# A change to a kernel

A Trainium2 kernel in raw Bass. Each change is traced through the code before it is run; then its result is given, and at the end why.

## The inputs

From the reference program:

~~~python
D_MODEL = 1024
BATCH = 1
SEQ = 1024
DEPTH = 2
N_HEADS = 16
HEAD_DIM = 64
ROPE_THETA = 10000.0
RMS_EPS = 1e-6
NEG_INF = -1e30
BIG = 1e30
NSA_KV_GROUPS = 2
CMP_BLOCK = 32
CMP_STRIDE = 16
CMP_HIDDEN = 256
SEL_BLOCK = 64
SEL_TOP_N = 16
WINDOW = 512
NSA_Q_BLOCK = 32
DSA_KV_RANK = 256
IDX_HEADS = 8
IDX_DIM = 64
DSA_TOP_K_MAX = 256
DSA_Q_BLOCK = 128
D_FF = 2816
CONV_WIDTH = 3
NSA_Q_W = N_HEADS * HEAD_DIM
NSA_KV_W = NSA_KV_GROUPS * HEAD_DIM
NSA_IN_W = NSA_Q_W + 6 * NSA_KV_W + 3 * N_HEADS
DSA_IN_W = N_HEADS * HEAD_DIM + DSA_KV_RANK + IDX_HEADS * IDX_DIM + IDX_DIM + IDX_HEADS
N_NSA = (DEPTH + 1) // 2
N_DSA = DEPTH // 2
kernel_name = "hybrid_nsa_dsa_convffn_trunk"
_drawn_inputs = setup_inputs
def setup_inputs(seed: int = 0) -> dict:
    key = jax.random.key(seed)
    ks = jax.random.split(key, 20)
    dh = HEAD_DIM
    def nrm(k, shape, scale):
        return jax.random.normal(k, shape, dtype=jnp.float32) * scale
    return {
        "x": nrm(ks[0], (BATCH, SEQ, D_MODEL), 1.0),
        "norm_g": 1.0 + nrm(ks[1], (DEPTH, 4, D_MODEL), 0.02),
        "nsa_w_in": nrm(ks[2], (N_NSA, D_MODEL, NSA_IN_W), D_MODEL ** -0.5),
        "nsa_cmp_pe_k": nrm(ks[3], (N_NSA, CMP_BLOCK, dh), 0.1),
        "nsa_cmp_w1_k": nrm(ks[4], (N_NSA, CMP_BLOCK * dh, CMP_HIDDEN), (CMP_BLOCK * dh) ** -0.5),
        "nsa_cmp_w2_k": nrm(ks[5], (N_NSA, CMP_HIDDEN, dh), CMP_HIDDEN ** -0.5),
        "nsa_cmp_pe_v": nrm(ks[6], (N_NSA, CMP_BLOCK, dh), 0.1),
        "nsa_cmp_w1_v": nrm(ks[7], (N_NSA, CMP_BLOCK * dh, CMP_HIDDEN), (CMP_BLOCK * dh) ** -0.5),
        "nsa_cmp_w2_v": nrm(ks[8], (N_NSA, CMP_HIDDEN, dh), CMP_HIDDEN ** -0.5),
        "nsa_w_out": nrm(ks[9], (N_NSA, N_HEADS * dh, D_MODEL), (N_HEADS * dh) ** -0.5),
        "dsa_w_in": nrm(ks[10], (N_DSA, D_MODEL, DSA_IN_W), D_MODEL ** -0.5),
        "dsa_kv_norm": 1.0 + nrm(ks[11], (N_DSA, DSA_KV_RANK), 0.02),
        "dsa_w_uk": nrm(ks[12], (N_DSA, DSA_KV_RANK, dh), DSA_KV_RANK ** -0.5),
        "dsa_w_uv": nrm(ks[13], (N_DSA, DSA_KV_RANK, dh), DSA_KV_RANK ** -0.5),
        "dsa_w_out": nrm(ks[14], (N_DSA, N_HEADS * dh, D_MODEL), (N_HEADS * dh) ** -0.5),
        "ffn_w_up": nrm(ks[15], (DEPTH, D_MODEL, 2 * D_FF), D_MODEL ** -0.5),
        "ffn_conv_w": nrm(ks[16], (DEPTH, CONV_WIDTH, 2 * D_FF), CONV_WIDTH ** -0.5),
        "ffn_conv_b": nrm(ks[17], (DEPTH, 2 * D_FF), 0.02),
        "ffn_w_down": nrm(ks[18], (DEPTH, D_FF, D_MODEL), D_FF ** -0.5),
    }
def setup_inputs(seed=0):
    import zlib
    import numpy as np
    out = dict(_drawn_inputs(seed))
    spreads = {}
    factors = {'nsa_cmp_pe_k': 2.682, 'dsa_kv_norm': 4.97}
    for name, (base, spread) in spreads.items():
        noise = np.random.default_rng([zlib.crc32(name.encode()), seed]).standard_normal(out[name].shape)
        drawn = base * np.exp(spread * noise) if base else spread * noise
        out[name] = __import__('jax').numpy.asarray(drawn.astype(out[name].dtype))
    for name, factor in factors.items():
        out[name] = (out[name] * factor).astype(out[name].dtype)
    return out
~~~

## The kernel

This version passes the check below. Parts that the changes do not touch are left out, as marked.

~~~python
import concourse.bass as bass
from concourse import mybir
from collections import namedtuple
from contextlib import ExitStack
F32 = mybir.dt.float32
F32R = mybir.dt.float32r
BF16 = mybir.dt.bfloat16
I32 = mybir.dt.int32
I16 = mybir.dt.int16
U16 = mybir.dt.uint16
ALU = mybir.AluOpType
ACT = mybir.ActivationFunctionType
AX = mybir.AxisListType
P = 128
T = 1024
D = 1024
DT = D // P
HALF = 512
QT = T // P
NH = 16
DH = 64
PAIRS = NH // 2
# ... lines 23 to 30 left out
MASKED = -1e30
# ... lines 32 to 49 left out
        for b, (raw, split) in enumerate(slots):
# ... lines 51 to 59 left out
        for b, (raw, split) in enumerate(slots):
# ... lines 61 to 67 left out
ROUNDS = 2 * PAIRS
# ... lines 69 to 107 left out
class AttentionPlan:
# ... lines 109 to 121 left out
    def step(self, us):
# ... lines 123 to 125 left out
    def place_peaks(self):
# ... lines 127 to 136 left out
        for x, p in enumerate(self.peaks):
            if p.r == 0:
                step = -1
            else:
                us = when[x] if p.r < 3 else max(when[x], self.begin[self.ends[p.r - 3] + 1] + 5.0)
                step = max(self.step(us), seen)
# ... lines 143 to 180 left out
def trunk(nc, A, out):
    ctx = ExitStack()
    with ctx:
        def semaphore(name):
            return ctx.enter_context(nc.semaphore(name))
        def sb(name, shape, dt, scope=None):
            return (scope or ctx).enter_context(nc.sbuf_tensor(name, shape, dt))
        HH = sb("HH", [P, DT, T], F32R)
        HL = sb("HL", [P, DT, T], F32R)
        WR = sb("WR", [P, 2, T], F32)
        WH = sb("WH", [P, 3, T], F32R)
        WL = sb("WL", [P, 3, T], F32R)
        COLS = sb("COLS", [P, 98], F32)
# ... lines 194 to 204 left out
        CONV = sb("CONV", [P, 3, P], F32, scope)
# ... lines 206 to 208 left out
        for name, shape, dt in (
                ("IDB", [P, P], BF16), ("MZ", [P, 5 * P], BF16), ("CMPM", [P, QT, P], BF16),
                ("KSA", [P, 2, T], F32R), ("KSB", [P, 2, T], F32R),
                ("KWA", [P, 2, T], F32R), ("KWB", [P, 2, T], F32R),
                ("KCA", [P, 2, 3 * DH], F32R), ("KCB", [P, 2, 3 * DH], F32R),
                ("VS", [P, 2, QT, P], F32), ("VW", [P, 2, QT, P], F32), ("VC", [P, 2, P], F32),
                ("ONB", [P, P], F32), ("G4", [P, 2, 3 * NH, 4], F32)):
            N[name] = sb("n_" + name, shape, dt, scope)
        inner = ExitStack()
        for name, shape, dt in (
                ("COS", [P, 1040], F32), ("SIN", [P, 1040], F32), ("QF", [P, HALF], F32),
                ("ROT", [P, HALF], F32), ("VT", [P, 2, HALF], F32),
                ("XF", [P, 2, 4, 2, DH], F32),
                ("XH", [P, 2, 4, 2, DH], F32R), ("XL", [P, 2, 4, 2, DH], F32R),
                ("GH", [P, 2, P], F32R), ("GL", [P, 2, P], F32R),
# ... lines 224 to 234 left out
        inner = ExitStack()
# ... lines 236 to 247 left out
        for tag in ("b", "c"):
# ... lines 249 to 253 left out
            inner = ExitStack()
# ... lines 255 to 262 left out
            inner = ExitStack()
# ... lines 264 to 266 left out
        M = {}
        scope = ExitStack()
        for name, shape, dt in (
                ("IDB", [P, P], BF16), ("MZ", [P, 5 * P], BF16),
                ("KDA", [P, 1, T], F32R), ("KDB", [P, 1, T], F32R), ("V", [P, 1, QT, P], F32)):
            M[name] = sb("m_" + name, shape, dt, scope)
# ... lines 273 to 276 left out
        for name, shape, dt in (
# ... lines 278 to 285 left out
            M[name] = sb("m_" + name, shape, dt, scope)
        inner = ExitStack()
        for name, shape, dt in (
                ("COS", [P, T], F32), ("SIN", [P, T], F32), ("QS", [P, 2, 2, IQ], F32R),
                ("QF", [P, IQ], F32), ("ROT", [P, IQ], F32), ("KIH", [P, T], F32R),
                ("KIL", [P, T], F32R), ("WI", [P, QT, 8], F32), ("VT", [P, 2, HALF], F32)):
            M[name] = sb("m_" + name, shape, dt, inner)
        latents = ExitStack()
        M["C"] = sb("m_C", [P, 2, T], F32, latents)
        latents.close()
        latents = ExitStack()
        for name, shape in (("CL", [P, 2, T]), ("WKVH", [P, 2, P]), ("WKVL", [P, 2, P])):
            M[name] = sb("m_" + name, shape, F32R, latents)
        latents.close()
        ranks = ExitStack()
        for name, dt in (("HI", I16), ("LO", U16)):
            M[name] = sb("m_" + name, [P, 33, P], dt, ranks)
        ranks.close()
# ... lines 304 to 309 stand in the diff
        def bank(b):
            return PS[:, b, :]
        x_save = nc.dram_tensor("x_save", [P, DT, T], F32).ap()
# ... lines 313 to 318 stand in the diff
        out_ev = semaphore("out_ev")
        k0_mm = semaphore("k0_mm")
        c_mm = semaphore("c_mm")
        k1_mm = semaphore("k1_mm")
        i_mm = semaphore("i_mm")
        proj = semaphore("a_proj")
# ... lines 325 to 327 left out
        plans = [AttentionPlan(("full", "near", "cmp"), 0.0, [(r // 2, r % 2) for r in range(ROUNDS)]),
                 AttentionPlan(("full",), 0.08, [(r % PAIRS, r // PAIRS) for r in range(ROUNDS)])]
        def attention_weights(n, infos, first):
            infos["q"] = [plan.one((first + m) % 2, (first + m) % 3, (proj, 16 * n + 2 * m + 2))
                          for m in range(PAIRS)]
# ... lines 333 to 347 left out
        L1 = {}
# ... lines 349 to 355 left out
        def load(sp, info, src, shape=None, it=0):
            if info["raw_before"] is not None:
                sp.wait_ge(w_split, at(info["raw_before"], it) + 1)
            dst = WR[:, info["raw"], :]
            if shape:
                dst = dst.rearrange("p (k n) -> p k n", k=shape)
            sp.dma_start(dst, src).then_inc(w_raw[info["raw"]], 16)
        def split(pool, info, it=0, after=False):
            r, s = info["raw"], info["split"]
            if after:
                pool.wait_ge(w_split, info["n"])
            pool.wait_ge(w_raw[r], at(info["landed"], it))
            if info["free"] is not None:
                sem, value, step = (*info["free"], 0)[:3]
                pool.wait_ge(sem, value + step * it if step else value)
            nc.gpsimd.tensor_tensor(TOUCH[:, :], WR[:, r, 0:1], WR[:, r, 0:1], ALU.mult)
            nc.gpsimd.tensor_scalar(WH[:, s, :], WR[:, r, :], 1.0, 0.0, ALU.mult,
                                    ALU.add).then_inc(w_hi, 1)
            pool.wait_ge(w_hi, at(info["n"], it) + 1)
            nc.gpsimd.tensor_tensor(WL[:, s, :], WR[:, r, :], WH[:, s, :].bitcast(F32),
                                    ALU.subtract).then_inc(w_split, 1)
# ... lines 377 to 382 left out
        def low_split_dve(dve, info):
# ... lines 384 to 386 left out
            nc.vector.tensor_tensor(WL[:, x, :], WR[:, r, :], WH[:, x, :].bitcast(F32),
                                    ALU.subtract).then_inc(w_split, 1)
# ... lines 389 to 396 left out
        def project(dst, info, hf, k0=0, k1=DT):
# ... lines 398 to 408 left out
        consts = semaphore("consts")
# ... lines 410 to 416 left out
        n_sq, n_acc, n_sum, n_root, n_rec, n_y, n_x, n_h, n_hh, n_hl = (
            [semaphore(f"n_{what}{hf}") for hf in range(2)]
# ... lines 419 to 430 left out
        def tokens(hf):
            return slice(hf * HALF, (hf + 1) * HALF)
# ... lines 433 to 456 left out
        def root_act(act, site, kind, hf):
            act.wait_ge(n_sum[hf], pass_no(site, kind) + 1)
            nc.scalar.activation(RT[site_buf[site]][:, hf, :], bank(7), ACT.Sqrt, bias=EPSC[:, 0:1],
                                 scale=1.0 / D).then_inc(n_root[hf], 1)
# ... lines 461 to 517 left out
        def first_norm_act(act):
# ... lines 519 to 522 left out
            for hf in range(2):
                act.wait_ge(n_sum[hf], 1)
                nc.scalar.activation(RT[0][:, hf, :], bank(6 + hf), ACT.Sqrt, bias=EPSC[:, 0:1],
                                     scale=1.0 / D).then_inc(n_root[hf], 1)
# ... lines 527 to 530 left out
        def first_norm_dve(dve):
            for hf in range(2):
                reciprocal_dve(dve, 0, "pre", hf)
                for dt in range(DT):
                    nc.vector.scalar_tensor_tensor(
                        out=SQ[0][:, hf, dt, :], in0=XT[0][:, dt, tokens(hf)],
                        scalar=g_col(0, 0, dt), in1=RT[0][:, hf, :], op0=ALU.mult,
                        op1=ALU.mult).then_inc(n_h[hf], 1)
                for dt in range(DT):
                    tok = tokens(hf)
                    dve.wait_ge(n_hh[hf], dt + 1)
                    nc.vector.tensor_tensor(HL[:, dt, tok], SQ[0][:, hf, dt, :],
                                            HH[:, dt, tok].bitcast(F32),
                                            ALU.subtract).then_inc(n_hl[hf], 1)
# ... lines 545 to 551 left out
        a_rot, a_t1, a_t2, a_qf, a_qhi, a_qlo, a_ready, a_pk, a_md, a_mc, a_me, a_ex, a_pv, a_ov = (
            semaphore("a_" + x) for x in ("rot", "t1", "t2", "qf", "qhi", "qlo", "ready", "pk", "md",
                                          "mc", "me", "ex", "pv", "ov"))
        a_rc, a_rr, a_tm, a_tt, a_hh, a_hl = (
            semaphore("a_" + x) for x in ("rc", "rr", "tm", "tt", "hh", "hl"))
        a_saved = [semaphore(f"a_saved{x}") for x in range(2)]
        a_slot = [semaphore(f"a_slot{x}") for x in range(3)]
        a_chain = [semaphore(f"a_chain{x}") for x in range(3)]
        class Layer:
            def __init__(self, n, B, ns, infos, keys, group):
# ... lines 562 to 578 left out
                self.tt0 = sum(ROUNDS * (x.nb - 1) for x in before)
                self.hl0 = ROUNDS * n
                self.slot0 = [80 * n * len(range(x, ROUNDS, 3)) for x in range(3)]
                self.chain0 = [80 * sum(len(range(x, ROUNDS * p.nb, s)) for p, s in zip(before, (3, 2)))
# ... lines 583 to 587 left out
            def chained(self, rb, part):
                return self.chain0[rb % self.ns] + 80 * (rb // self.ns) + (32, 48, 80)[part]
        A0 = Layer(0, N, 3, L0, dict(full=("KSA", "KSB", "VS"), near=("KWA", "KWB", "VW")),
                   lambda m: m // 4)
        A1 = Layer(1, M, 2, L1, dict(full=("KDA", "KDB", "V")), lambda m: 0)
        def rotate_act(dst, src, scale=1.0):
            for q in range(4):
                o = 32 * (q ^ 1)
                last = nc.scalar.activation(dst[32 * q:32 * q + 32, :], src[o:o + 32, :], ACT.Copy,
                                            scale=scale)
# ... lines 598 to 604 stand in the diff
            sp.dma_start(ql_save[k], low.bitcast(F32)).then_inc(a_saved[k % 2], 16)
        def project_queries_pe(pe, a, k, b):
            if k % 2 == 0:
                pe.wait_ge(w_split, a.infos["q"][k // 2]["n"] + 1)
            project(bank(b), a.infos["q"][k // 2], k % 2).then_inc(proj, 1)
        def query_high(r, h, c0=0, w=HALF):
# ... lines 611 to 620 left out
            i = 4 * hf + p.ii
            if hf == 0:
                return 0, (i + 1) * P
            if p.kind == "full":
                return (0, HALF) if p.c == 0 else (HALF, (i - 3) * P)
            return ((i - 4) * P, HALF) if p.c == 0 else (i * P, P)
# ... lines 627 to 632 stand in the diff
                sp.wait_ge(qk, a.qk0 + a.plan.ends[r - 3] + 1)
            high = qh_save[k].rearrange("(h d) t -> d h t", h=2)
            low = ql_save[k].rearrange("(h d) t -> d h t", h=2)
            for half in range(2):
                dst = WH[64 * half:64 * half + 64, s, :].bitcast(F32).rearrange("d (h t) -> d h t", h=2)
                sp.dma_start(dst, high).then_inc(a_slot[s], 16)
            dst = WL[64:128, s, :].bitcast(F32).rearrange("d (h t) -> d h t", h=2)
            sp.dma_start(dst, low).then_inc(a_slot[s], 16)
# ... lines 641 to 679 left out
        def scores_pe(pe, a, u):
# ... lines 681 to 686 left out
            dst = PS[:, u % 3, 0:n.w]
# ... lines 688 to 719 left out
        def values_pe(pe, a, u):
# ... lines 721 to 729 left out
            else:
                if n.first and n.g >= 2:
                    pe.wait_ge(a_ov, a.ov0 + n.g - 1)
                V = B[a.keys[n.kind][2]]
# ... lines 734 to 782 left out
        def attention_act(act, a):
            plan = a.plan
            queries_saved(act, a)
            for s in range(-1, plan.steps):
# ... lines 787 to 795 left out
                for y in plan.ring_at.get(s, ()):
                    if plan.ring[y][0] == "rows":
                        rows_act(act, a, y, plan.ring[y][1])
                if s < plan.NU and plan.units[s].last:
                    evict_act(act, a, s)
                if a.n == 1 and s in LATE_MASKS:
# ... lines 802 to 807 stand in the diff
            dve.wait_ge(a_pk, a.pk0 + y + 1)
            if r >= 2 and a.plan.peaks[x - 1].r != r:
                dve.wait_ge(a_me, a.me0 + r - 1)
            col = p.h * 4 * nb + a.plan.kinds.index(p.kind) * 4 + p.ii
            if p.kind == "cmp":
                src = PS[:, 3 + y % 3, 0:4 * DH].rearrange("p (i n) -> p i n", i=4)
                mask = B["CMPM"][:, 4 * hf:4 * hf + 4, 0:DH]
                dst = B["CS"][:, p.h, :].rearrange("p (i n) -> p i n", i=4)
                if r >= 1:
                    dve.wait_ge(a_mc, a.mc0 + a.plan.extra[r - 1])
                nc.vector.tensor_tensor(dst, src, mask, ALU.add).then_inc(a_md, 1)
                dve.wait_ge(a_md, a.md0 + x + 1)
                nc.vector.tensor_reduce(B["NM"][:, r % 2, col:col + 4], dst, op=ALU.max,
# ... lines 821 to 824 left out
            dst = B["NM"][:, r % 2, col + 64 * p.c:col + 64 * p.c + 1]
            src = PS[:, 3 + y % 3, 0:w]
            if "MASK" in B and i >= 2:
                mask = mask_tile(a, i, k0 // P, w // P)
                dve.wait_ge(sem1["mask"], i - 1)
            elif hf == 0 or p.c == 1:
                mask = B["MZ"][:, 5 * P - w:5 * P]
            elif p.kind == "near":
                mask = B["MZ"][:, 0:HALF]
            else:
                nc.vector.tensor_reduce(dst, src, op=ALU.max, axis=AX.X).then_inc(a_md, 1)
# ... lines 836 to 838 left out
            nc.vector.tensor_tensor_reduce(out=B["JUNK"][:, x % 2, 0:w], in0=src, in1=mask, scale=1.0,
                                           scalar=-3e38, op0=ALU.add, op1=ALU.max,
                                           accum_out=dst).then_inc(a_md, 1)
# ... lines 842 to 848 left out
        def sums_dve(dve, a, rb):
# ... lines 850 to 859 left out
            nc.vector.tensor_tensor(R5, R4, a.B["G4"][:, hf, gate:gate + 4:3, :],
                                    ALU.mult).then_inc(a_rr, 1)
        def apply_dve(dve, a, rb):
            slot, r, b = rb % a.ns, rb // a.nb, rb % a.nb
            T, TMP = a.B["T"][:, r % 2, :], a.B["TMP"][:, :]
# ... lines 865 to 869 left out
            nc.vector.tensor_tensor(T if b == 0 else TMP, a.B["OP"][:, slot, :], a.B["RB"][:, slot, :],
                                    ALU.mult).then_inc(a_tm, 1)
            if b:
                dve.wait_ge(a_tm, a.rb0 + rb + 1)
                nc.vector.tensor_tensor(T, T, TMP, ALU.add).then_inc(a_tt, 1)
        def output_low_dve(dve, a, r):
            dve.wait_ge(a_hh, a.hl0 + r + 1)
            m, hf = a.order[r]
            dst = HL[:, m, tokens(hf)]
            nc.vector.tensor_tensor(dst, a.B["T"][:, r % 2, :],
                                    HH[:, m, tokens(hf)].bitcast(F32),
                                    ALU.subtract).then_inc(a_hl, 1)
        def attention_dve(dve, a):
            plan = a.plan
            queries_saved(dve, a)
# ... lines 885 to 896 left out
                for rb in plan.sums_at.get(s, ()):
                    sums_dve(dve, a, rb)
                for rb in plan.apply_at.get(s, ()):
                    apply_dve(dve, a, rb)
                for r in plan.low_at.get(s, ()):
                    output_low_dve(dve, a, r)
# ... lines 903 to 914 stand in the diff
                    rows_sp(sp, a, r)
                if 0 <= s < plan.NU and s == plan.closes[plan.units[s].rb]:
                    rb = plan.units[s].rb
                    slot = rb % a.ns
                    sp.wait_ge(a_ov, a.ov0 + 2 * (rb + 1))
# ... lines 920 to 936 left out
            sp.wait_ge(a_hl, a.hl0 + ROUNDS)
# ... lines 938 to 940 left out
        def outproj_pe(pe, a, n):
            for k in range(2 * DT):
                if k % DT == 0:
                    pe.wait_ge(a_hl, a.hl0 + (a.first_half if k == 0 else ROUNDS))
# ... lines 945 to 953 left out
        def outproj_act(act, a, n):
            site = 2 * n + 1
            squares, highs = {2: (0, 3), 3: (3, 6), 4: (6, 8)}, {6: (0, 4), 7: (4, 8)}
            for k in range(2 * DT):
                hf, m = k // DT, k % DT
                act.wait_ge(out_mm, 16 * n + k + 1)
                if k == 0:
                    act.wait_ge(a_hl, a.hl0 + ROUNDS)
                post_square_act(act, site, hf, m, bank(k % 4))
                nc.scalar.activation(Y[n][:, m, tokens(hf)], bank(k % 4), ACT.Copy).then_inc(out_ev, 1)
# ... lines 964 to 1000 left out
        class Ffn:
            def __init__(self, tag):
                self.up, self.dn = up_mm, down_mm
                self.zero = semaphore(tag + "_zero")
                self.ue = semaphore(tag + "_ue")
# ... lines 1006 to 1068 left out
        def up_act(act, n, g):
            gg, B = GROUPS * n + g, FF[n]
            hf = g // HALF_GROUPS
            for c in range(2):
                ch = 2 * (g % HALF_GROUPS) + c
                for vg in range(2):
# ... lines 1075 to 1088 left out
                    nc.scalar.activation(C[:, c, :], bank(t), ACT.Identity, bias=tap(n, 3, ch, vg),
                                         scale=tap(n, 2, ch, vg)).then_inc(f.ue, 1)
# ... lines 1091 to 1264 left out
        def dsa_q(m):
            return columns("dsa_w_in", m * P)
# ... lines 1267 to 1324 left out
                nc.gpsimd.tensor_tensor(rot, rot, N["SIN"][:, tokens(k % 2)],
                                        ALU.mult).then_inc(a_t2, 1)
# ... lines 1327 to 1388 left out
        def prep0_act(act):
# ... lines 1390 to 1395 left out
            for u in range(15):
                if u < 14:
# ... lines 1398 to 1430 left out
                    else:
                        act.wait_ge(S["vtr"], 3 + hf)
                        nc.scalar.activation(N["VT"][64:128, hf, :], src[64:128, :], ACT.Exp,
                                             scale=-1.0).then_inc(S["ev"], 1)
                if u >= 1 and (u - 1) // 2 in VAL_TILES:
# ... lines 1436 to 1439 left out
                    V = N["VS"] if j == 3 else N["VW"]
# ... lines 1441 to 1494 left out
        def prep0_dve(dve):
# ... lines 1496 to 1525 left out
            for u in range(15):
                if u < 14 and u // 2 in KEY_TILES:
                    j, hf = u // 2, u % 2
                    tok = slice(hf * HALF, (hf + 1) * HALF)
                    dve.wait_ge(S["consts"], 16 * 7)
                    dve.wait_ge(S["ev"], u + 1)
                    QF, ROT = N["QF"], N["ROT"]
                    link(nc.vector.tensor_tensor(QF[:, :], QF[:, :], N["COS"][:, tok], ALU.mult))
                    link(nc.vector.tensor_tensor(ROT[:, :], ROT[:, :], N["SIN"][:, tok], ALU.mult))
                    nc.vector.tensor_tensor(QF[:, :], QF[:, :], ROT[:, :], ALU.add).then_inc(S["rope"], 1)
# ... lines 1536 to 1556 left out
            for q in range(8):
# ... lines 1558 to 1567 left out
                nc.vector.tensor_tensor(N["XL"][:, q % 2, :, :, :], N["XF"][:, q % 2, :, :, :],
                                        N["XH"][:, q % 2, :, :, :].bitcast(F32),
                                        ALU.subtract).then_inc(S["xl"], 1)
            GF = N["VT"][:, 0, 0:2 * P].rearrange("p (a n) -> p a n", a=2)
            for kv in range(2):
                dve.wait_ge(S["gh"], kv + 1)
                nc.vector.tensor_tensor(N["GL"][:, :, :], GF, N["GH"][:, :, :].bitcast(F32),
                                        ALU.subtract).then_inc(S["gl"], 1)
            dve.wait_ge(S["c2ev"], 1)
            QF, ROT = (N[x][:, 0:P].rearrange("p (g n) -> p g n", g=2) for x in ("QF", "ROT"))
# ... lines 1578 to 1581 left out
            nc.vector.tensor_tensor(QF, QF, ROT, ALU.add).then_inc(S["rope"], 1)
            dve.wait_ge(S["rope"], 5)
            dve.wait_ge(S["rh"], 9)
            nc.vector.tensor_tensor(N["KCA"][64:128, :, DH:2 * DH], QF[64:128],
                                    N["KCB"][64:128, :, DH:2 * DH].bitcast(F32),
                                    ALU.subtract).then_inc(a_ready, 1)
            for k in range(ROUNDS + 1):
                if k < ROUNDS:
                    dve.wait_ge(a_rot, a.q0 + k + 1)
                    if k >= 2:
                        dve.wait_ge(a_qlo, a.q0 + k - 1)
                    nc.vector.scalar_tensor_tensor(out=N["QFQ"][:, k % 2, :], in0=bank(6 + k % 2),
                                                   scalar=0.125, in1=N["COS"][:, tokens(k % 2)],
                                                   op0=ALU.mult, op1=ALU.mult).then_inc(a_t1, 1)
                if k >= 1:
                    dve.wait_ge(a_qhi, a.q0 + k)
                    nc.vector.tensor_tensor(N["QLQ"][:, (k - 1) % 2, :], N["QFQ"][:, (k - 1) % 2, :],
                                            N["QHQ"][:, (k - 1) % 2, :].bitcast(F32),
                                            ALU.subtract).then_inc(a_qlo, 1)
                if k < ROUNDS:
                    dve.wait_ge(a_t1, a.q0 + k + 1)
                    dve.wait_ge(a_t2, a.q0 + k + 1)
                    nc.vector.tensor_tensor(N["QFQ"][:, k % 2, :], N["QFQ"][:, k % 2, :],
                                            N["ROTQ"][:, k % 2, :], ALU.add).then_inc(a_qf, 1)
            dve.wait_ge(S["gs"], 64)
            dve.sem_inc(a_ready, 1)
        prep0 = dict(sp_loads=prep0_loads, sp=prep0_sp, pool=prep0_pool, pe=prep0_pe, act=prep0_act,
                     dve=prep0_dve)
# ... lines 1610 to 1628 stand in the diff
        def index_bank():
            return PS[:, 6:8, :].rearrange("p b n -> p (b n)")[:, T - IQ:T]
        def prep1_loads(sp):
            for j, col in enumerate((1024, 1152)):
                load(sp, L1["c"][j], columns("dsa_w_in", col), DT)
        def prep1_sp(sp):
            S, a = sem1, A1
            for j, col in ((2, 1728), (3, 1736)):
                load(sp, L1["c"][j], columns("dsa_w_in", col), DT)
# ... lines 1638 to 1640 left out
            for dst, src in ((M["COS"][:, :], A["c_cos"][:, 0:T]), (M["SIN"][:, :], A["c_sin"][:, 0:T]),
                             (M["IDB"][:, :].bitcast(U16), A["c_identb"]),
                             (M["MZ"][:, 4 * P:5 * P].bitcast(U16), A["c_tri"])):
                sp.dma_start(dst, src).then_inc(S["consts"], 16)
            for n, name in enumerate(("dsa_w_uk", "dsa_w_uv")):
                sp.dma_start(M["WKVF"][:, :, DH * n:DH * n + DH],
                             A[name][0].rearrange("(a p) d -> p a d", p=P)).then_inc(S["wkv"], 16)
            for j in range(4):
# ... lines 1649 to 1690 stand in the diff
                for blk in range(4):
                    last = nc.tensor.transpose(PS[:, 4 + v % 2, blk * P:(blk + 1) * P],
                                               M["VT"][:, v % 2, blk * P:(blk + 1) * P], IDENT[:, :])
                last.then_inc(S["vtr"], 1)
            def sums():
                pe.wait_ge(S["sq"], 4)
                for hf in range(2):
                    for c in range(2):
                        last = nc.tensor.matmul(bank(6 + hf), ONES[:, :], M["R"][:, c, tokens(hf)],
                                                start=c == 0, stop=c == 1)
                    last.then_inc(S["sum"], 1)
            def queries(j):
                info = L1["i"][j]
# ... lines 1704 to 1730 left out
            for x, (j, hf) in enumerate(LATENT_UNITS):
                pe.wait_ge(w_split, L1["c"][j]["n"] + 1)
# ... lines 1733 to 1738 left out
                project(bank(x % 4), L1["c"][j], hf).then_inc(k1_mm, 1)
# ... lines 1740 to 1766 left out
            for k in range(ROUNDS):
# ... lines 1768 to 1770 left out
                if k >= 4:
                    pe.wait_ge(a_rot, A1.q0 + k - 3)
                project_queries_pe(pe, A1, k, 4 + k % 4)
        def prep1_act(act):
            S, a = sem1, A1
            QF, ROT = M["QF"], M["ROT"]
            def turn(c, src, w, scale=1.0):
                if c:
                    act.wait_ge(S["rope"], c)
                rotate_act(ROT[:, 0:w], src, scale).then_inc(S["rot"], 1)
# ... lines 1781 to 1790 left out
            def relu(j, n):
# ... lines 1792 to 1795 left out
                if x >= 2:
                    act.wait_ge(S["acc"], x - 1)
                flat = PS[:, 2 * (n % 2):2 * (n % 2) + 2, :].rearrange("p b n -> p (b n)")
                nc.scalar.activation(M["R"][:, n % 2, 0:w], flat[:, 0:w], ACT.Relu).then_inc(S["rel"], 1)
            def latent_turn(hf):
                act.wait_ge(S["kv"], hf + 1)
                act.wait_ge(S["vtr"], 2)
                nc.scalar.activation(M["VT"][:, hf, :], bank(4 + hf), ACT.Copy).then_inc(S["ev"], 1)
# ... lines 1804 to 1819 left out
            for x, (j, hf) in enumerate(LATENT_UNITS):
# ... lines 1821 to 1828 left out
                else:
                    nc.scalar.activation(M["VT"][:, hf, :], src, ACT.Copy).then_inc(S["ev"], 1)
# ... lines 1831 to 1837 left out
                if x == 6:
                    for hf in range(2):
                        act.wait_ge(S["sum"], hf + 1)
                        nc.scalar.activation(M["E1"][:, tokens(hf)], bank(6 + hf), ACT.Sqrt,
                                             bias=EPSC[:, 0:1], scale=1.0 / 256).then_inc(S["root"], 1)
# ... lines 1843 to 1870 left out
                    index_high(3, 7)
                if n == 3:
                    values(0)
                if n == 5:
                    values(1)
            for n in range(12):
# ... lines 1877 to 1887 stand in the diff
                    last = nc.scalar.activation(tile_of("MASK", i), tile_of("HI" if bit < 15 else "LO", i),
# ... lines 1889 to 1910 stand in the diff
            act.wait_ge(sem1["nonsel"], i - 1)
            nc.scalar.activation(tile_of("MASK", i), tile_of("MASK", i), ACT.Copy,
                                 scale=MASKED).then_inc(sem1["mask"], 1)
        chained1 = [0]
        def link1(dve, instruction):
            instruction.then_inc(sem1["chain"], 1)
            chained1[0] += 1
            dve.wait_ge(sem1["chain"], chained1[0])
        def threshold_bits(dve, source, bits, before):
            S, CNT, CAND, KT, PW = sem1, M["CNT"], M["CAND"], M["KT"], M["PW"]
            link1(dve, nc.vector.tensor_tensor(KT[:, :], M["KK"][:, :], M["TMUL"][:, :], ALU.mult))
            nc.vector.tensor_tensor(KT[:, :], KT[:, :], M["TCON"][:, :], ALU.add)
            nc.vector.memset(CAND[:, :], float(1 << (bits - 1)) - 0.5).then_inc(S["cand"], 1)
            dve.wait_ge(S["cand"], before + 1)
            for bit in range(bits):
                x = bits - 1 - bit
                for i in DVE_TILES:
                    nc.vector.tensor_scalar(tile_of("MASK", i), tile_of(source, i), CAND[:, i - 2:i - 1],
                                            None, ALU.is_lt, ALU.add, accum_out=CNT[:, i - 2:i - 1])
                link1(dve, nc.vector.tensor_tensor(M["CM"][:, :], CAND[:, :],
                                                   PW[:, x:x + 1].broadcast_to([P, 6]), ALU.subtract))
                dve.wait_ge(S["sgn"], before + bit + 1)
# ... lines 1933 to 1936 left out
                dst = CAND if not last else M["TA"] if source == "HI" else M["TB"]
                step = nc.vector.tensor_tensor(dst[:, :], M["CM"][:, :], M["STEP"][:, :], ALU.add)
                if last:
                    link1(dve, step)
                else:
                    step.then_inc(S["cand"], 1)
                    dve.wait_ge(S["cand"], before + bit + 2)
        def mask_dve(dve, i):
# ... lines 1945 to 1947 left out
            dve.wait_ge(sem1["signed"], 7)
# ... lines 1949 to 1956 left out
            nc.vector.scalar_tensor_tensor(out=tile_of("MASK", i), in0=Z, scalar=thr, in1=equal,
                                           op0=ALU.is_lt, op1=ALU.add).then_inc(sem1["nonsel"], 1)
            dve.wait_ge(sem1["nonsel"], i - 1)
        def prep1_dve(dve):
            S = sem1
            QF, ROT = M["QF"], M["ROT"]
            def rope(c, src, w, tok, scale=1.0):
# ... lines 1964 to 1967 left out
                nc.vector.scalar_tensor_tensor(out=QF[:, 0:w], in0=src, scalar=scale, in1=M["COS"][:, tok],
                                               op0=ALU.mult, op1=ALU.mult).then_inc(S["t1"], 1)
                link1(dve, nc.vector.tensor_tensor(ROT[:, 0:w], ROT[:, 0:w], M["SIN"][:, tok], ALU.mult))
                nc.vector.tensor_tensor(QF[:, 0:w], QF[:, 0:w], ROT[:, 0:w], ALU.add).then_inc(S["rope"], 1)
            def index_rope(j, c):
                rope(c, index_bank(), IQ, slice(T - IQ, T), 0.125)
            def index_low(j, c):
# ... lines 1975 to 1978 left out
                nc.vector.tensor_tensor(QS[0:64, j % 2, 1, :], QF[64:128, :],
                                        QS[64:128, j % 2, 1, :].bitcast(F32),
                                        ALU.subtract).then_inc(S["rl"], 1)
            def latent_low(hf):
                dve.wait_ge(S["rh"], 5 + hf)
                tok = tokens(hf)
                nc.vector.tensor_tensor(M["KDA"][64:128, 0, tok], QF[0:64, 0:HALF],
                                        M["KDA"][0:64, 0, tok].bitcast(F32),
                                        ALU.subtract).then_inc(S["rl"], 1)
            def accumulate(j, n):
# ... lines 1989 to 1991 left out
                if n % 2:
                    dve.wait_ge(S["acc"], x)
                nc.vector.scalar_tensor_tensor(
                    out=tile_of("Z", i), in0=M["R"][:, n % 2, 0:(i + 1) * P],
                    scalar=M["WI"][:, i, 2 * j + h:2 * j + h + 1], in1=tile_of("Z", i), op0=ALU.mult,
                    op1=ALU.add).then_inc(S["acc"], 1)
# ... lines 1998 to 2105 left out
            dve.sem_inc(S["signed"], 1)
# ... lines 2107 to 2216 left out
        def _(dve):
# ... lines 2218 to 2224 left out
            for n in range(4):
                dve.wait_ge(cols_tr, n + 1)
                w = (98, P, P, 96)[n]
                dst = COLS[:, :] if n == 0 else CONV[:, n - 1, 0:w]
# ... lines 2229 to 2301 left out
    tok = np.arange(T).reshape(QT, P)
# ... lines 2303 to 2315 left out
def kernel(**inputs):
# ... lines 2317 to 2320 left out
    arrays, A = {}, {}
    given = {name: np.ascontiguousarray(inputs[name]) for name in _INS}
    for name, a in {**given, **tables()}.items():
        arrays[f"in_{name}"] = a
        A[name] = nc.dram_tensor(f"in_{name}", a.shape, mybir.dt.from_np(a.dtype),
# ... lines 2326 to 2329 left out
~~~

## The check

Each version is built for the chip and then run in the instruction-level simulator with its race detector on. The run must end, and the outputs must be finite and agree with the reference within bounds. A version can fail by a data race, a semaphore race, a deadlock, NaN or inf, wrong values, a read of memory that it has not written, or a refusal by the build. The simulator fills memory that was never written with NaN and refuses most reads of bytes that still belong to an earlier tile. The race detector takes semaphore waits and drains, with what follows from them, as order. Queue order serves between TensorE's matmuls and transposes, except in the row-tile case below; on another engine it does not order a compute instruction's write after an earlier compute instruction's read, whatever the distance. It also counts as data races, when nothing orders them, two engines on one PSUM bank and 32-partition quadrant, reads included; two matmuls from different row tiles of one tiling mode into one bank and quadrant; and two Pool instructions in which different Q7 cores both read or both write the same 16 partitions, the cores being counted from each operand's start partition. A wait on an engine's compute instruction covers its earlier compute instructions. Most reads of SBUF or PSUM bytes last written under another tensor's name are refused, padding included.

## Change 1, to the kernel above

~~~diff
--- before.py
+++ after.py
@@ -304,6 +304,10 @@
         inner.close()
         inner = ExitStack()
         attention_buffers(M, "m_", 2, 1)
+        for name, shape, dt in (
+                ("LV", [P, 2, HALF], F32), ("LT", [P, 2, HALF], F32), ("LH", [P, 2, HALF], F32R),
+                ("LL", [P, 2, HALF], F32R), ("LC", [P, HALF], F32), ("LS", [P, HALF], F32)):
+            M[name] = sb("m_" + name, shape, dt, inner)
         inner.close()
         scope.close()
         PS = ctx.enter_context(nc.psum_tensor("PS", [P, 8, HALF], F32))
@@ -313,6 +317,7 @@
         gate_save = nc.dram_tensor("gate_save", [3 * NH, T], F32).ap()
         qh_save = nc.dram_tensor("qh_save", [ROUNDS, P, HALF], F32).ap()
         ql_save = nc.dram_tensor("ql_save", [ROUNDS, P, HALF], F32).ap()
+        raw_save = nc.dram_tensor("raw_save", [PAIRS, P, HALF], F32).ap()
         r_save = [nc.dram_tensor(f"r_save{n}", [3 * ROUNDS, 2, HALF], F32).ap() for n in range(2)]
         plan = WeightPlan()
         out_mm = semaphore("out_mm")
@@ -598,7 +603,9 @@
             return last
         def queries_saved(engine, a):
             for x in range(2):
-                engine.wait_ge(a_saved[x], a.saved0 + 32 * PAIRS)
+                engine.wait_ge(a_saved[x], a.saved0 + 32 * (PAIRS if a.n == 0 else PAIRS // 2))
+            if a.n == 1:
+                engine.wait_ge(sem1["turn1"], 16 * PAIRS)
         def save_queries_sp(sp, a, k, high, low):
             sp.wait_ge(a_qlo, a.q0 + k + 1)
             sp.dma_start(qh_save[k], high.bitcast(F32)).then_inc(a_saved[k % 2], 16)
@@ -627,6 +634,8 @@
         def load_queries_sp(sp, a, r):
             s = r % 3
             k = 2 * a.order[r][0] + a.order[r][1]
+            if a.n == 1:
+                sp.wait_ge(a_saved[r % 2], a.saved0 + 32 * (r // 2 + 1))
             if r < 3:
                 sp.wait_ge(proj, a.q0 + 2 * PAIRS)
             else:
@@ -802,6 +811,8 @@
                     mask_act(act, LATE_MASKS[s])
                 for r in plan.low_at.get(s, ()):
                     output_high_act(act, a, r)
+                if a.n == 1 and s in LATE_HIGHS:
+                    late_high_act(act, LATE_HIGHS[s])
         def peak_dve(dve, a, y, x):
             p = a.plan.peaks[x]
             B, r, nb, hf = a.B, p.r, a.nb, a.order[p.r][1]
@@ -903,12 +914,19 @@
         def attention_pool(pool, a):
             pool.wait_ge(proj, a.q0 + 2 * PAIRS)
             nc.gpsimd.memset(WL[0:64, :, :].bitcast(F32), 0.0).then_inc(a_ready, 1)
+            if a.n == 1:
+                for m in range(PAIRS):
+                    late_queries_pool(pool, m)
         def attention_sp(sp, a, wout, layer_no):
             plan = a.plan
             for k in range(2):
                 load(sp, a.infos["out"][k], wout(k), DT)
             queries_saved(sp, a)
             for s in range(-1, plan.steps):
+                if a.n == 1 and s in LATE_LOADS:
+                    late_load_sp(sp, LATE_LOADS[s])
+                if a.n == 1 and s in LATE_SAVES:
+                    late_save_sp(sp, LATE_SAVES[s])
                 for r in plan.loads_at.get(s, ()):
                     load_queries_sp(sp, a, r)
                 for r in plan.rows_at.get(s, ()):
@@ -1610,19 +1628,58 @@
         sem1 = {name: semaphore("k1_" + name) for name in (
             "consts", "wkv", "ev", "rope", "rh", "rl", "vtr", "vdone", "sq", "sum", "root", "cn",
             "wh", "wl", "ch", "cl", "kv", "chain", "rot", "t1", "sc", "rel",
-            "acc", "cand", "sgn", "signed", "nonsel", "mask", "turn0", "turn1")}
+            "acc", "cand", "sgn", "signed", "nonsel", "mask", "turn0", "turn1", "late0", "late1")}
         LATENT_UNITS = [(0, 0), (1, 0), (2, 0), (0, 1), (1, 1), (2, 1), (3, 0), (3, 1)]
         LATE_MASKS = {3: 4, 14: 5, 25: 6, 36: 7}
         ACT_TILES = (6, 7)
         DVE_TILES = (2, 3, 4, 5)
-        def query_value(k):
-            return M["VT"][:, 0, :] if k % 2 else M["QF"][:, 0:HALF]
-        def query_turned(k):
-            return M["VT"][:, 1, :] if k % 2 else M["ROT"][:, 0:HALF]
-        def query_part(part, k):
+        LATE_LOADS = {6 * m + 1: m for m in range(PAIRS)}
+        LATE_HIGHS = {6 * m + 9: m for m in range(PAIRS)}
+        LATE_SAVES = {6 * m + 12: m for m in range(PAIRS)}
+        QUERY, TURNED = M["QF"][:, 0:HALF], M["ROT"][:, 0:HALF]
+        def query_part(part, m):
             flat = M["QS"][:, :, :, :].rearrange("p s h n -> p (s h n)")
-            o = HALF * (2 * part + k % 2)
+            o = HALF * (2 * part + m % 2)
             return flat[:, o:o + HALF]
+        def late_load_sp(sp, m):
+            if m == 0:
+                sp.wait_ge(sem1["nonsel"], 1)
+                sp.dma_start(M["LC"][:, :], A["c_cos"][:, HALF:T]).then_inc(sem1["consts"], 16)
+                sp.dma_start(M["LS"][:, :], A["c_sin"][:, HALF:T]).then_inc(sem1["consts"], 16)
+            else:
+                sp.wait_ge(a_qlo, A1.q0 + PAIRS + m - 1)
+            sp.dma_start(M["LV"][:, m % 2, :], raw_save[m]).then_inc(sem1[f"late{m % 2}"], 16)
+            for q in range(4):
+                o = 32 * (q ^ 1)
+                sp.dma_start(M["LT"][32 * q:32 * q + 32, m % 2, :], raw_save[m][o:o + 32, :]
+                             ).then_inc(sem1[f"late{m % 2}"], 16)
+        def late_queries_pool(pool, m):
+            a, e, x = A1, PAIRS + m, m % 2
+            value, turned = M["LV"][:, x, :], M["LT"][:, x, :]
+            if m == 0:
+                pool.wait_ge(sem1["consts"], 96)
+            pool.wait_ge(sem1[f"late{x}"], 80 * (m // 2 + 1))
+            nc.gpsimd.tensor_tensor(value, value, M["LC"][:, :], ALU.mult).then_inc(a_t1, 1)
+            nc.gpsimd.tensor_tensor(turned, turned, M["LS"][:, :], ALU.mult).then_inc(a_t2, 1)
+            pool.wait_ge(a_t1, a.q0 + e + 1)
+            pool.wait_ge(a_t2, a.q0 + e + 1)
+            nc.gpsimd.tensor_tensor(value, value, turned, ALU.add).then_inc(a_qf, 1)
+            pool.wait_ge(a_qhi, a.q0 + e + 1)
+            if m >= 2:
+                pool.wait_ge(a_saved[x], a.saved0 + 32 * (e // 2))
+            nc.gpsimd.tensor_tensor(M["LL"][:, x, :], value, M["LH"][:, x, :].bitcast(F32),
+                                    ALU.subtract).then_inc(a_qlo, 1)
+        def late_high_act(act, m):
+            a, e, x = A1, PAIRS + m, m % 2
+            act.wait_ge(a_qf, a.q0 + e + 1)
+            if m >= 2:
+                act.wait_ge(a_saved[x], a.saved0 + 32 * (e // 2))
+            nc.scalar.activation(M["LH"][:, x, :], M["LV"][:, x, :], ACT.Copy).then_inc(a_qhi, 1)
+        def late_save_sp(sp, m):
+            e, k, x = PAIRS + m, 2 * m + 1, m % 2
+            sp.wait_ge(a_qlo, A1.q0 + e + 1)
+            sp.dma_start(qh_save[k], M["LH"][:, x, :].bitcast(F32)).then_inc(a_saved[e % 2], 16)
+            sp.dma_start(ql_save[k], M["LL"][:, x, :].bitcast(F32)).then_inc(a_saved[e % 2], 16)
         def tile_of(name, i):
             o = i * (i + 1) // 2 - (0 if name == "MASK" else 3)
             return M[name][:, o:o + i + 1, :].rearrange("p b n -> p (b n)")
@@ -1649,42 +1706,42 @@
                 load(sp, L1["i"][j], columns("dsa_w_in", 1280 + P * j), DT)
             for m in range(2):
                 load(sp, L1["q"][m], dsa_q(m), DT)
-            for k in range(ROUNDS + 2):
-                if k < ROUNDS:
-                    sp.wait_ge(a_rot, a.q0 + k + 1)
-                    value, turned = query_value(k), query_turned(k)
+            for m in range(PAIRS + 1):
+                if m < PAIRS:
+                    sp.wait_ge(a_rot, a.q0 + 2 * m + 1)
                     for q in range(4):
                         o = 32 * (q ^ 1)
-                        sp.dma_start(turned[32 * q:32 * q + 32, :], value[o:o + 32, :]
-                                     ).then_inc(S[f"turn{k % 2}"], 16)
-                    if k % 2 == 0 and k // 2 + 2 < PAIRS:
-                        load(sp, L1["q"][k // 2 + 2], dsa_q(k // 2 + 2), DT)
-                if k >= 2:
-                    save_queries_sp(sp, a, k - 2, query_part(0, k - 2), query_part(1, k - 2))
+                        sp.dma_start(TURNED[32 * q:32 * q + 32, :], QUERY[o:o + 32, :]
+                                     ).then_inc(S["turn0"], 16)
+                    if m + 2 < PAIRS:
+                        load(sp, L1["q"][m + 2], dsa_q(m + 2), DT)
+                    sp.wait_ge(a_rot, a.q0 + 2 * m + 2)
+                    sp.dma_start(raw_save[m], M["VT"][:, m % 2, :]).then_inc(S["turn1"], 16)
+                if m >= 1:
+                    sp.wait_ge(a_qlo, a.q0 + m)
+                    sp.dma_start(qh_save[2 * m - 2], query_part(0, m - 1).bitcast(F32)
+                                 ).then_inc(a_saved[(m - 1) % 2], 16)
+                    sp.dma_start(ql_save[2 * m - 2], query_part(1, m - 1).bitcast(F32)
+                                 ).then_inc(a_saved[(m - 1) % 2], 16)
         def prep1_pool(pool):
             S, a = sem1, A1
             split(pool, L1["c"][0], after=True)
             for x in L1["c"][1:] + L1["i"] + L1["q"][0:2]:
                 split(pool, x)
-            def query_low_part(k):
-                pool.wait_ge(a_qhi, a.q0 + k + 1)
-                if k >= 2:
-                    pool.wait_ge(a_saved[k % 2], a.saved0 + 32 * (k // 2))
-                nc.gpsimd.tensor_tensor(query_part(1, k), query_value(k),
-                                        query_part(0, k).bitcast(F32), ALU.subtract).then_inc(a_qlo, 1)
-            for k in range(ROUNDS):
-                value, turned, tok = query_value(k), query_turned(k), tokens(k % 2)
-                pool.wait_ge(S[f"turn{k % 2}"], 64 * (k // 2 + 1))
-                nc.gpsimd.tensor_tensor(value, value, M["COS"][:, tok], ALU.mult).then_inc(a_t1, 1)
-                nc.gpsimd.tensor_tensor(turned, turned, M["SIN"][:, tok], ALU.mult).then_inc(a_t2, 1)
-                pool.wait_ge(a_t1, a.q0 + k + 1)
-                pool.wait_ge(a_t2, a.q0 + k + 1)
-                nc.gpsimd.tensor_tensor(value, value, turned, ALU.add).then_inc(a_qf, 1)
-                if k % 2 and k // 2 + 2 < PAIRS:
-                    split(pool, L1["q"][k // 2 + 2])
-                if k >= 1:
-                    query_low_part(k - 1)
-            query_low_part(ROUNDS - 1)
+            for m in range(PAIRS):
+                pool.wait_ge(S["turn0"], 64 * (m + 1))
+                nc.gpsimd.tensor_tensor(QUERY, QUERY, M["COS"][:, 0:HALF], ALU.mult).then_inc(a_t1, 1)
+                nc.gpsimd.tensor_tensor(TURNED, TURNED, M["SIN"][:, 0:HALF], ALU.mult).then_inc(a_t2, 1)
+                pool.wait_ge(a_t1, a.q0 + m + 1)
+                pool.wait_ge(a_t2, a.q0 + m + 1)
+                nc.gpsimd.tensor_tensor(QUERY, QUERY, TURNED, ALU.add).then_inc(a_qf, 1)
+                if m + 2 < PAIRS:
+                    split(pool, L1["q"][m + 2])
+                pool.wait_ge(a_qhi, a.q0 + m + 1)
+                if m >= 2:
+                    pool.wait_ge(a_saved[m % 2], a.saved0 + 32 * (m // 2))
+                nc.gpsimd.tensor_tensor(query_part(1, m), QUERY, query_part(0, m).bitcast(F32),
+                                        ALU.subtract).then_inc(a_qlo, 1)
         def prep1_pe(pe):
             S = sem1
             def transposes(v):
@@ -1877,11 +1934,21 @@
                 relu(3, n)
             act.wait_ge(S["acc"], 48)
             act.sem_inc(a_ready, 1)
-            def query_high_part(k):
-                act.wait_ge(a_qf, a.q0 + k + 1)
-                if k >= 2:
-                    act.wait_ge(a_saved[k % 2], a.saved0 + 32 * (k // 2))
-                nc.scalar.activation(query_part(0, k), query_value(k), ACT.Copy).then_inc(a_qhi, 1)
+            def query_step(m, step):
+                if step < 2:
+                    k = 2 * m + step
+                    act.wait_ge(proj, a.q0 + k + 1)
+                    if step == 0:
+                        act.wait_ge(a_qlo, a.q0 + m)
+                    elif m >= 2:
+                        act.wait_ge(S["turn1"], 16 * (m - 1))
+                    dst = M["VT"][:, m % 2, :] if step else QUERY
+                    nc.scalar.activation(dst, bank(4 + k % 4), ACT.Copy, scale=0.125).then_inc(a_rot, 1)
+                    return
+                act.wait_ge(a_qf, a.q0 + m + 1)
+                if m >= 2:
+                    act.wait_ge(a_saved[m % 2], a.saved0 + 32 * (m // 2))
+                nc.scalar.activation(query_part(0, m), QUERY, ACT.Copy).then_inc(a_qhi, 1)
             for bit in range(31):
                 act.wait_ge(S["cand"], bit + 1)
                 for i in ACT_TILES:
@@ -1889,22 +1956,13 @@
                                                 ACT.Sign, bias=M["CAND"][:, i - 2:i - 1], scale=-1.0,
                                                 accum_out=M["CNT"][:, i - 2:i - 1])
                 last.then_inc(S["sgn"], 1)
-                k = bit // 2
-                if bit % 2 == 0:
-                    act.wait_ge(proj, a.q0 + k + 1)
-                    if k >= 2:
-                        act.wait_ge(a_qlo, a.q0 + k - 1)
-                    nc.scalar.activation(query_value(k), bank(4 + k % 4), ACT.Copy,
-                                         scale=0.125).then_inc(a_rot, 1)
-                elif k >= 1:
-                    query_high_part(k - 1)
+                if bit < 3 * PAIRS:
+                    query_step(bit // 3, bit % 3)
                 if 16 <= bit < 28 and bit % 2 == 0:
                     i = 2 + (bit - 16) // 2
                     act.wait_ge(S["signed"], 1)
                     nc.scalar.activation(tile_of("Z", i), tile_of("Z", i), ACT.Copy,
                                          scale=M["SG"][:, i - 2:i - 1]).then_inc(S["signed"], 1)
-            query_high_part(14)
-            query_high_part(15)
             for i in (2, 3):
                 mask_act(act, i)
         def mask_act(act, i):
~~~

### Trace

1. Hunks in order.
 - Buffers LV, LT, LH, LL, LC, LS join layer 1's attention scope.
 - A DRAM tensor `raw_save` of 8 slots appears.
 - `queries_saved` lowers its `a_saved` count for layer 1 and adds a wait on `turn1`.
 - `load_queries_sp` gains an `a_saved` wait.
 - `attention_act`, `attention_pool` and `attention_sp` gain the late work.
 - Semaphores `late0` and `late1`, three step tables and the late functions are added.
 - The SP and Pool parts of prep1 handle only the eight even queries; odd ones are copied raw to `raw_save`.
 - ACT's bit loop calls `query_step(bit // 3, bit % 3)`; two trailing `query_high_part` calls go.

2. Space and operands. The growth is 4096 × 4 for LV, LT, LH, LL plus 2048 × 2 for LC, LS, which is 20480 bytes per partition. The left-out `attention_buffers` prevents a total. Pool operands are all SBUF, and the DMAs move SBUF to or from DRAM. The PSUM source `bank(4 + k % 4)` goes to ACT. Nothing illegal shows.

3. PSUM eviction. PE waits `a_rot` >= q0 + k - 3 for k >= 4. ACT increments `a_rot` for k = 2m at bit 3m and for k = 2m+1 at bit 3m+1, so in k order: k = 4 needs one increment, by k = 0, which used bank 4; k = 15 needs 12, up to k = 11, bank 7. Banks agree, and the total stays 16. Bits 0 to 23 cover eight m, inside 31.

4. Even-query chain. At m = 0 ACT writes QUERY and SP issues four turning DMAs on `turn0` (64). Pool waits 64, multiplies and adds, ACT makes the high part, Pool the low. At m = 1 ACT's step 0 waits `a_qlo` >= q0 + 1, so the Pool has finished with QUERY and TURNED. `turn0` is therefore one batch of four at a time, every wait taking the whole batch: 64(m+1), 512 at m = 7. Could one semaphore in place of two mix batches? The `a_qlo` wait rules that out.

5. Early saves. SP adds 32 to `a_saved[m % 2]` per m; Pool and ACT at m >= 2 wait 32·(m // 2): 32 at m = 2, 96 at m = 7. The m = 2 saves are issued only after `a_qlo` 3, which comes after that wait, so one pair is outstanding per semaphore. The totals are 128 each, which is `32 * (PAIRS // 2)`.

6. Odd queries: the VT slots and `turn1`. The lines are
 `sp.dma_start(raw_save[m], M["VT"][:, m % 2, :]).then_inc(S["turn1"], 16)`
 and, on ACT, `elif m >= 2: act.wait_ge(S["turn1"], 16 * (m - 1))`.
 By hand: m = 0: ACT writes VT slot 0 at bit 1 (`a_rot` q0+2), and SP issues copy 0. m = 1: ACT writes slot 1 at bit 4 with no `turn1` wait (`a_rot` q0+4), and SP issues copy 1. m = 2: at bit 7 ACT waits `turn1` >= 16 and overwrites slot 0, which copy 0 reads.
 Can copy 1 supply that 16?

7. What lies on SP between copy 0 and copy 1: `a_rot` >= q0+3, the four turning DMAs, perhaps `load` of q[3] with its `w_split` wait, then `a_rot` >= q0+4. `a_rot` is ACT's count and ACT has waited on no `turn1` value by then. The even chain's `turn0`, `a_qf`, `a_qhi` and `a_qlo` say nothing of copy 0. The weight waits concern WR and its splits. So nothing orders copy 1's issue after copy 0's completion.
 Both are on SP's queue. The Trainium skill's DMA page says completion is not FIFO per issuing engine, and that two DMAs in flight sharing one semaphore can let a wait pass before the earlier one has fully landed. Copy 1's sixteen increments, or a mixture of both copies', can meet `turn1` >= 16 while copy 0 is still reading slot 0.

8. A middle and the last trip. m = 3: ACT waits 32, and copy 2, issued after `a_rot` q0+6, can be in flight beside copies 0 and 1. m = 7: ACT waits 96, meant for copies 0 to 5, with copy 6 (issued after `a_rot` q0+14) able to contribute. The fault recurs for each m from 2 to 7. The removed code used `turn{k % 2}`, one semaphore per parity; `raw_save` now runs two slots on one. The consequence beside it is that ACT's write to VT slot 0 is unordered with copy 0's read, a data race with the same root.

9. End of that semaphore: `queries_saved` waits 16·8 = 128, the full sum, which no mixture can meet early. `raw_save` is read after it on SP, so the late loads read written DRAM.

10. Late slots. `late{x}` takes 80 per m (one value DMA, four turning). The load of m = 2 waits `a_qlo` q0+9, that is late low 0, which follows ACT's high 0 through `a_qhi`. Pool then waits 160. One batch per semaphore. `consts` reaches 96 from the four printed DMAs (64) plus LC and LS; lines 1638 to 1640 are not shown.

11. Late highs and saves. e = 8 + m; at m = 2 both ACT and Pool wait `a_saved[0]` >= 32·5 = 160, early 128 plus late save 0. At m = 7, 32·7 = 224 on `a_saved[1]`. `a_t1`, `a_t2`, `a_qf`, `a_qhi` and `a_qlo` total 8 + 8 = 16 as before. The product waits on the Pool's own `a_t1` and `a_t2` stand before the add.

12. Query loads. r = 8 + m has e = r and waits 32·(r // 2 + 1): r = 8 needs 160 on `a_saved[0]`, the late save 0 at step 12. Could the load sit on SP ahead of the save? A load with r >= 3 is held until round r - 3 ends, so r = 8 follows round 5's units; the exact steps are left out. ACT's high m at 6m+9 precedes the save at 6m+12 and follows the load at 6m+1. No cycle shows.

13. Aliased bytes. LV and its neighbours reuse prep1's region. SP first writes there after `queries_saved` and `nonsel` >= 1, behind DVE's threshold loops, which waited on ACT's `sgn`. Whether `mask_dve` for later tiles reads anything in that region is in left-out lines.

14. Weighing. The counts of banks, saves and late work agree. The fault printed in full is `turn1`: ACT's wait of 16 at m = 2 can be met by either of two unordered copies, certain as an ordering fault on every schedule. The VT data race is its consequence and could be named instead. The forecast is a semaphore race on `turn1`.

Verdict before the run: it fails with a semaphore race (chance of passing: 7 in 100).

### Result

The version passed the check. It also gave the right result on a Trainium2 chip.

## Why change 1 passed

A near version failed with a data race:

~~~text
RaceCondition: Single-core race (core 0)
WRITE(m_LC) without proper synchronization with prior op READ(m_LO) which is DVE instruction #2304, but this WRITE is only synchronized with DVE instructions through #2286. The current op is SDMA packets on HWDGE queue of SP (qSPDynamicHW) engines 0,1,2,3,4,5,6,7,8,9,10,11,12,13,14,15 (#634 on engine 0).
[cut]
~~~

From that version to this one:

~~~diff
--- before.py
+++ after.py
@@ -1643,5 +1643,9 @@
             return flat[:, o:o + HALF]
         def late_load_sp(sp, m):
-            if m >= 2:
+            if m == 0:
+                sp.wait_ge(sem1["nonsel"], 1)
+                sp.dma_start(M["LC"][:, :], A["c_cos"][:, HALF:T]).then_inc(sem1["consts"], 16)
+                sp.dma_start(M["LS"][:, :], A["c_sin"][:, HALF:T]).then_inc(sem1["consts"], 16)
+            else:
                 sp.wait_ge(a_qlo, A1.q0 + PAIRS + m - 1)
             sp.dma_start(M["LV"][:, m % 2, :], raw_save[m]).then_inc(sem1[f"late{m % 2}"], 16)
@@ -1720,7 +1724,4 @@
                     sp.dma_start(ql_save[2 * m - 2], query_part(1, m - 1).bitcast(F32)
                                  ).then_inc(a_saved[(m - 1) % 2], 16)
-            queries_saved(sp, a)
-            sp.dma_start(M["LC"][:, :], A["c_cos"][:, HALF:T]).then_inc(S["consts"], 16)
-            sp.dma_start(M["LS"][:, :], A["c_sin"][:, HALF:T]).then_inc(S["consts"], 16)
         def prep1_pool(pool):
             S, a = sem1, A1
~~~

Storage first. The message names WRITE(m_LC) against READ(m_LO) by DVE, ordered only through #2286, short of #2304. The near version stood LC and LS behind `queries_saved(sp, a)`, but queries finish at ACT bit 23 while thresholding runs to bit 30 and DVE still reads LO (likely `tile_of(source, i)`). Now `sp.wait_ge(sem1["nonsel"], 1)` precedes both loads. `nonsel` rises on DVE in `mask_dve`, on a compute instruction, and a wait on an engine's compute instruction covers its earlier compute instructions; ACT's LO reads come through `sgn`. SP issues LV and LT later; Pool and ACT writes follow by `late` and `a_qf`.

The shared `turn1` is the second risk. Before query m's step 1, ACT's step 0 waits `a_qlo` >= q0 + m, met only after Pool's `turn0` >= 64m. Those turning DMAs of m-1 were issued after copy m-2 on SP. Turning (32 partitions) and copy (128) both take k = 16 on one row's rings, and the DMA page has each engine's increment land after its earlier writes. So copy m-2 has landed, its increments included, before VT slot m % 2 is overwritten. At m = 2, `turn0` 128 covers copy 0, so `turn1` >= 16 already holds. The deciding rules: the check's wait rule and the DMA page's strongly ordered write.

The trace in hindsight. Step 7 failed. It held that "`turn0`, `a_qf`, `a_qhi` and `a_qlo` say nothing of copy 0", looking only for an order between copy 0's completion and copy 1's issue. What matters is what ACT already knows at bit 7. At bit 6 it ran `act.wait_ge(a_qlo, a.q0 + m)` with m = 2; that rests on Pool's `turn0` 128, whose last four DMAs SP issued after copy 0, on the same engines. The page's strongly ordered increment was on hand; only its warning about shared semaphores was used. Step 8's recurrence and its VT data race fall with it, as does step 14's "certain as an ordering fault on every schedule": the passing version has none of them. Step 2 made a harmless slip: its "the DMAs move SBUF to or from DRAM" leaves out the turning DMAs, which copy QUERY to TURNED within SBUF. Step 13 came to the line the near run turned on, `nonsel` >= 1 before the first LC write, but closed weakly, without naming LO as the bytes still read after the query saves.

To carry over. Before calling a shared DMA semaphore ambiguous, list what the waiting engine has already waited for: a later DMA on the same SP row and the same 16 engines, known complete, covers the earlier one. When loads move into reused SBUF, check that their wait covers the last reader of the old tensor.
